# A change to a kernel

A Trainium2 kernel in Tile. Each change is traced through the code before it is run; then its result is given, and at the end why.

## The inputs

From the reference program:

~~~python
D_MODEL = 1024
BATCH = 1
SEQ = 512
DEPTH = 1
M_HEADS = 4
M_DV = 128
M_DQK = 64
M_CHUNK = 64
M_CONV = 4
A_HEADS = 8
A_DH = 64
IDX_HEADS = 8
IDX_DIM = 64
TOPK_MAX = 256
Q_BLOCK = 128
REL_BUCKETS = 32
REL_MAX_DIST = 128
D_FF = 2816
FFN_CONV = 3
EPS = 1e-6
M_WIDTH = M_HEADS * M_DV
A_WIDTH = A_HEADS * A_DH
D_MIX = M_WIDTH + A_WIDTH
IN_SIZES = (M_HEADS * M_DQK, M_HEADS * M_DQK, M_WIDTH, M_WIDTH, M_HEADS, M_HEADS,
            A_WIDTH, A_WIDTH, A_WIDTH, IDX_HEADS * IDX_DIM, IDX_DIM, IDX_HEADS)
D_IN = 2 * M_HEADS * M_DQK + 2 * M_WIDTH + 2 * M_HEADS + 3 * A_WIDTH + IDX_HEADS * IDX_DIM + IDX_DIM + IDX_HEADS
_first_inputs = first_inputs
_narrow_inputs = first_inputs
CHUNK = 64
SUB_CHUNK = 16
HG_DK = 128
HG_HEADS = D_MODEL // HG_DK
HG_DV = D_MODEL // HG_HEADS
HG_FD = HG_HEADS * HG_DK
HG_DI = HG_HEADS * HG_DV
LB_TAIL_LOGIT = 2.0
GM_BLOCK = 128
GM_WIDTH = D_MODEL
GM_GROUPS = 8
GM_CG = GM_WIDTH // GM_GROUPS
LN_EPS = 1e-5
RMS_EPS = 1e-6
def setup_inputs(seed=0):
    out = dict(first_inputs(seed))
    for name, value in second_inputs(seed + 1).items():
        if name != "x":
            out[name + "_2"] = value
    for name, value in third_inputs(seed + 2).items():
        if name != "x":
            out[name + "_3"] = value
    return out
def setup_inputs(seed=0):
    import zlib
    import numpy as np
    out = dict(_drawn_inputs(seed))
    spreads = {}
    factors = {'pool_scale_3': 3.314}
    for name, (base, spread) in spreads.items():
        noise = np.random.default_rng([zlib.crc32(name.encode()), seed]).standard_normal(out[name].shape)
        drawn = base * np.exp(spread * noise) if base else spread * noise
        out[name] = __import__('jax').numpy.asarray(drawn.astype(out[name].dtype))
    for name, factor in factors.items():
        out[name] = (out[name] * factor).astype(out[name].dtype)
    return out
~~~

## The kernel

This version passes the check below. Parts that the changes do not touch are left out, as marked.

~~~python
import math
from contextlib import ExitStack
import numpy as np
import concourse.bass as bass
import concourse.tile as tile
from concourse import mybir
from concourse._compat import with_exitstack
from concourse.masks import make_identity
F32 = mybir.dt.float32
F32R = mybir.dt.float32r
I32 = mybir.dt.int32
U32 = mybir.dt.uint32
AF = mybir.ActivationFunctionType
ALU = mybir.AluOpType
AX = mybir.AxisListType
P = 128
S = 512
D = 1024
NT = S // P
KT = D // P
NEG = -1.0e30
GONE = -3.0e38
D_FF = 2816
N_EXP = 32
class Env:
    BANKS = {"gemm": 4, "aux": 3, "hold": 1}
    def __init__(self, ctx, tc):
        self.tc, self.nc = tc, tc.nc
        nc = self.nc
        self.cst = ctx.enter_context(tc.tile_pool(name="cst", bufs=1))
        self.wl = ctx.enter_context(tc.tile_pool(name="wl", bufs=3))
        self.wh = ctx.enter_context(tc.tile_pool(name="wh", bufs=2))
        self.wo = ctx.enter_context(tc.tile_pool(name="wo", bufs=2))
        self.psp = ctx.enter_context(tc.tile_pool(name="ps", bufs=4, space=bass.MemoryType.PSUM))
        self.dram = ctx.enter_context(tc.tile_pool(name="dr", bufs=1, space=bass.MemoryType.DRAM))
        self.ident = self.cst.tile([P, P], F32, name="ident")
        make_identity(nc, self.ident)
        self.half = self.cst.tile([P, 1], F32, name="half")
# ... lines 39 to 42 left out
    def ring(self, nm, dt=F32):
        pools = self.rings[nm]
        pool, tag = pools[self.at[nm] % len(pools)]
        self.at[nm] += 1
        return pool.tile([P, 4, 512], dt, tag=tag, name=self.name(nm))
    def widen(self, ctx, **more):
        before = self.rings
        self.rings = dict(before)
        for nm, n in more.items():
            self.rings[nm] = before[nm] + [(ctx.enter_context(self.tc.tile_pool(name=self.name(nm), bufs=n)), nm)] * n
        self.at = dict.fromkeys(before, 0)
        def back():
            self.rings, self.at = before, dict.fromkeys(before, 0)
        ctx.callback(back)
    def name(self, s):
        self.n += 1
        return f"{s}_{self.n}"
    def ps(self, s, tag="aux"):
        return self.psp.tile([P, 512], F32, tag=tag, name=self.name(s), bufs=self.BANKS[tag])
    def weights(self, srcs, nk, n):
        nc = self.nc
        land = self.ring("wl")
        for dst, src in srcs(land):
            nc.sync.dma_start(dst, src)
        hi = self.ring("wh", F32R)
        lo = self.ring("wo", F32R)
        nc.scalar.activation(hi[:, :nk, :n], land[:, :nk, :n], AF.Copy)
        nc.vector.tensor_tensor(lo[:, :nk, :n], land[:, :nk, :n], hi[:, :nk, :n].bitcast(F32), op=ALU.subtract)
        return hi, lo
    def wblock(self, w, k0, nk, c0, n):
        src = w[k0 * P:(k0 + nk) * P, c0:c0 + n].rearrange("(k p) n -> p k n", p=P)
        return self.weights(lambda land: [(land[:, :nk, :n], src)], nk, n)
    def split(self, hi, lo, src, scale=None):
        nc = self.nc
        if scale is None:
            nc.scalar.activation(hi, src, AF.Copy)
            nc.vector.tensor_tensor(lo, src, hi.bitcast(F32), op=ALU.subtract)
        else:
            nc.scalar.activation(hi, src, AF.Copy, scale=scale)
            nc.vector.scalar_tensor_tensor(lo, src, scale, hi.bitcast(F32), op0=ALU.mult, op1=ALU.subtract)
    def slot(self, nm, dt=F32):
        return self.act.tile([P, 4, 512], dt, tag="b8", name=self.name(nm))
    def acts(self, k):
        out = []
        for _ in range((k + 3) // 4):
            hi = self.slot("ah", F32R)
            lo = self.slot("al", F32R)
            out.append((hi, lo))
        return out
    def mm3(self, out, st, mv, first, last):
        mm = self.nc.tensor.matmul
        mm(out, st[0], mv[0], start=first, stop=False)
        mm(out, st[1], mv[0], start=False, stop=False)
        mm(out, st[0], mv[1], start=False, stop=last)
    def gemm_tok(self, xs, K, w, c0, cn, consume):
        for cc in range(c0, c0 + cn, 512):
# ... lines 99 to 113 left out
    def gemm_feat(self, xs, K, w, c0, cn, consume, split=1):
        for cc in range(c0, c0 + cn, 512):
            n = min(512, c0 + cn - cc)
            self.feat_block(xs, K, lambda k0, nk: self.wblock(w, k0, nk, cc, n), n, cc, consume, split)
            split = 1
# ... lines 119 to 138 left out
    def bcast(self, pool, src, n, tag):
        t = pool.tile([P, n], F32, tag=tag, name=self.name(tag))
        self.nc.sync.dma_start(t, src.rearrange("(o n) -> o n", o=1).broadcast_to([P, n]))
        return t
    def transpose_in(self, xs, t, src, k=KT):
        for g in range(0, k, 4):
            pt = self.ps("pt").rearrange("p (a b) -> p a b", a=4)
            for j in range(4):
                self.nc.tensor.transpose(pt[:, j, :], src[:, (g + j) * P:(g + j + 1) * P], self.ident)
            hi, lo = xs[g // 4]
            ts = slice(t * P, (t + 1) * P)
            self.split(hi[:, :, ts], lo[:, :, ts], pt)
    def rstd(self, pool, ssq, n, eps, tag):
        nc = self.nc
        shape = list(ssq.shape)
        v = pool.tile(shape, F32, tag=tag + "v", name=self.name(tag))
        r = pool.tile(shape, F32, tag=tag + "r", name=self.name(tag))
        nc.vector.tensor_scalar(v, ssq, 1.0 / n, eps, op0=ALU.mult, op1=ALU.add)
        nc.gpsimd.tensor_tensor(r, v, self.half[:shape[0], :].to_broadcast(shape), op=ALU.pow)
        return r
    def rms(self, pool, x, gain, eps, out, scratch=None):
        nc = self.nc
        ss = pool.tile([P, 1], F32, tag="ss", name=self.name("ss"))
        nc.scalar.activation(out if scratch is None else scratch, x, AF.Square, accum_out=ss)
        r = self.rstd(pool, ss, x.shape[-1], eps, "rs")
        nc.vector.scalar_tensor_tensor(out, x, r, gain, op0=ALU.mult, op1=ALU.mult)
    def layer_norm(self, pool, x, eps, out, tag=""):
        nc = self.nc
        st = pool.tile([P, 2, 6], F32, tag="bn" + tag, name=self.name("bn"))
        for i in range(2):
            nc.vector.bn_stats(st[:, i, :], x[:, i * 512:(i + 1) * 512])
        mv = pool.tile([P, 2], F32, tag="mv" + tag, name=self.name("mv"))
        nc.vector.bn_aggr(mv, st)
        r = self.rstd(pool, mv[:, 1:2], 1, eps, "rs" + tag)
        m = pool.tile([P, 1], F32, tag="nm" + tag, name=self.name("nm"))
        nc.vector.scalar_tensor_tensor(m, mv[:, 0:1], -1.0, r, op0=ALU.mult, op1=ALU.mult)
        nc.scalar.activation(out, x, AF.Identity, bias=m, scale=r)
M_H, M_DQK, M_DV, M_L = 4, 64, 128, 64
A_H = 8
def block1(e, a, res):
# ... lines 179 to 182 left out
    e.act = blk.enter_context(tc.tile_pool(name="act", bufs=6))
    h = e.acts(KT)
    with ExitStack() as ph:
        tmp = ph.enter_context(tc.tile_pool(name="tmp1", bufs=2))
        sm = ph.enter_context(tc.tile_pool(name="sm1", bufs=2))
        gain = e.bcast(tmp, a["norm_mix"][0], D, "gain")
        for t in range(NT):
            xt = tmp.tile([P, D], F32, tag="xt", name=e.name("xt"))
            nc.sync.dma_start(xt, xd[:, t, :])
            y = tmp.tile([P, D], F32, tag="y", name=e.name("y"))
            e.rms(sm, xt, gain, 1e-6, y)
            e.transpose_in(h, t, y)
    with ExitStack() as ph:
        fm = ph.enter_context(tc.tile_pool(name="fm", bufs=12))
        mix = ph.enter_context(tc.tile_pool(name="mix", bufs=1))
        sm = ph.enter_context(tc.tile_pool(name="sm", bufs=2))
        t2p = ph.enter_context(tc.tile_pool(name="t2p", bufs=7))
        def t2(nm):
            return t2p.tile([P, S], F32, tag="t2", name=e.name(nm))
        def small(k0, nk):
            cols = ((0, 1536, 4), (32, 1540, 4), (40, 3656, 8), (64, 3592, 64))
            def srcs(land):
                nc.gpsimd.memset(land[:, :nk, :64], 0.0)
                return [(land[:, :nk, d:d + n],
                         w_in[k0 * P:(k0 + nk) * P, c:c + n].rearrange("(k p) n -> p k n", p=P))
                        for d, c, n in cols]
            return e.weights(srcs, nk, P)
        zs, zi = t2("zs"), t2("zi")
        g1 = mix.tile([P, S], F32, name="g1")
        g2 = mix.tile([P, S], F32, name="g2")
        zf, bc, cc, cx = g2[96:100, :], g1[32:36, :], g1[64:68, :], g1[96:100, :]
        iwt, mtop, emt, wk = g1[0:4, :], g2[0:4, :], g2[32:36, :], g2[64:68, :]
        ib = mix.tile([4, 1], F32, name="ib")
        fb = mix.tile([P, 1], F32, name="fb")
        nc.sync.dma_start(ib, a["i_bias"].rearrange("o h -> h o"))
        nc.sync.dma_start(fb[32:36, :], a["f_bias"].rearrange("o h -> h o"))
        def got_small(c, m, pz):
            nc.scalar.activation(zs, pz, AF.Copy)
            nc.vector.tensor_scalar(zi[0:4, :], pz[0:4, :], ib, None, op0=ALU.add)
            nc.vector.tensor_scalar(zf, pz[32:36, :], fb[32:36, :], None, op0=ALU.add)
        e.feat_block(h, KT, small, P, 0, got_small)
        def keep(dst):
            def f(c, m, pz):
                q = fm.tile([P, S], F32, tag="fm", name=e.name("fm"))
                nc.scalar.activation(q, pz, AF.Copy)
                dst.append(q)
            return f
        kn = mix.tile([P, 1], F32, name="kn")
        for i in range(2):
            nc.sync.dma_start(kn[i * 64:(i + 1) * 64, :], a["idx_k_norm"].rearrange("o h -> h o"))
        iw = mix.tile([P, NT, 8], F32, name="iw")
        kx = mix.tile([P, S], F32, name="kx")
        kss = sm.tile([P, NT], F32, tag="kss", name="kss")
# ... lines 236 to 241 left out
        for t in range(NT):
            scr = sm.tile([P, 64], F32, tag="scr", name=e.name("scr"))
# ... lines 244 to 246 left out
        for t in range(NT):
            kd = sm.tile([P, 2, 64], F32, tag="kd", name=e.name("kd"))
# ... lines 249 to 251 left out
        nc.scalar.activation(kx, pk2, AF.Copy, scale=kn)
        rb = mix.tile([32, A_H], F32, name="rb")
# ... lines 254 to 260 left out
        rrd = e.dram.tile([A_H, 384], F32, name="rrd")
# ... lines 262 to 266 left out
        strip = mix.tile([P, A_H, 256], F32, name="strip")
        for hh in range(0, A_H, 2):
            sk = t2("sk")
            nc.sync.dma_start(sk.rearrange("p (h j) -> p h j", h=2),
                              bass.AP(tensor=rrd.tensor, offset=rrd.offset + 384 * hh, ap=[[1, P], [384, 2], [1, 256]]))
            pk = e.ps("pk")
            nc.tensor.matmul(pk, back, sk, start=True, stop=True)
            nc.scalar.activation(strip[:, hh:hh + 2, :], pk.rearrange("p (h j) -> p h j", h=2), AF.Copy)
        cm = mix.tile([P, P], F32, name="cm")
# ... lines 276 to 281 left out
        def chunks(v):
            return v.rearrange("p (c l) -> p c l", l=M_L)
# ... lines 284 to 295 left out
        gl = mix.tile([4, 8], F32, name="gl")
        nc.vector.tensor_copy(gl, chunks(bc)[:, :, M_L - 1])
        ml = mix.tile([4, 8], F32, name="ml")
        nc.vector.tensor_tensor(ml, gl, chunks(cx)[:, :, M_L - 1], op=ALU.add)
        mm = mix.tile([4, 9], F32, name="mm")
# ... lines 301 to 308 left out
        gm = mix.tile([4, 8], F32, name="gm")
# ... lines 310 to 312 left out
        dec = mix.tile([4, 8], F32, name="dec")
        nc.vector.tensor_tensor(dec, gm, mm[:, 0:8], op=ALU.add)
        nc.scalar.activation(dec, dec, AF.Exp)
        sel2 = mix.tile([4, 2, P], F32, name="sel2")
# ... lines 317 to 320 left out
        sel1 = mix.tile([4, 4, P], F32, name="sel1")
# ... lines 322 to 324 left out
        gt = mix.tile([P, 3, NT, 4], F32, name="gt")
# ... lines 326 to 333 left out
        dcol = mix.tile([P, 2, 8], F32, name="dcol")
        nc.vector.tensor_copy(dcol, pd[:, :16].rearrange("p (j c) -> p j c", j=2))
        cmT = mix.tile([P, P], F32, name="cmT")
# ... lines 337 to 341 left out
        for qt in range(1, NT):
            n = (qt + 1) * P
            sc = mix.tile([P, n], F32, name=f"sc{qt}")
            for hh in range(8):
                p0 = 64 * (hh % 2)
                pi = e.ps("pi")
                nc.tensor.matmul(pi[:, :n], iq[hh // 2][p0:p0 + 64, qt * P:(qt + 1) * P], kx[p0:p0 + 64, :n],
                                 start=True, stop=True)
                r = t2("ir")
                nc.scalar.activation(r[:, :n], pi[:, :n], AF.Relu, scale=0.125)
                if hh == 0:
                    nc.vector.tensor_scalar(sc, r[:, :n], iw[:, qt, 0:1], None, op0=ALU.mult)
# ... lines 354 to 356 left out
            for rd in range(16):
                m8 = sm.tile([P, 8], F32, tag="m8", name=e.name("m8"))
# ... lines 359 to 365 left out
        ag = res.tile([P, 2, NT, 512], F32, tag="res", name="ag")
        av, go = ag[:, 0], ag[:, 1]
        def got_av(t, c, n, pz):
            nc.scalar.activation(av[:, t, :], pz, AF.Copy)
        e.gemm_tok(h, KT, w_in, 2568, 512, got_av)
        at = {}
        def logits(qt, hh):
# ... lines 373 to 376 left out
            if hh == 0:
                at["rs", qt] = sm.tile([P, A_H], F32, tag="rs8", name=e.name("rs"))
# ... lines 379 to 381 left out
            bm = sm.tile([P, 256], F32, tag="bm", name=e.name("bm"))
# ... lines 383 to 388 left out
            nm = sm.tile([P, 1], F32, tag="nm", name=e.name("nm"))
            nc.vector.tensor_reduce(nm, lg[:, :n], axis=AX.X, op=ALU.max, negate=True)
            nc.scalar.activation(lg[:, :n], lg[:, :n], AF.Exp, bias=nm, accum_out=at["rs", qt][:, hh:hh + 1])
            at["lg", qt, hh] = lg
        def turned(qt, hh):
            n = (qt + 1) * P
            lg = at.pop(("lg", qt, hh))
            pp = e.ps("pp")
            for j in range(qt + 1):
                nc.tensor.transpose(pp[:, j * P:(j + 1) * P], lg[:, j * P:(j + 1) * P], e.ident)
            pt = t2("pt")
            nc.scalar.activation(pt[:, :n], pp[:, :n], AF.Copy)
            at["pt", qt, hh] = pt
        def valued(qt, hh):
# ... lines 403 to 410 left out
            ri = sm.tile([P, A_H], F32, tag="ri", name=e.name("ri"))
            nc.vector.reciprocal(ri, at["rs", qt])
            ha = sm.tile([P, 512], F32, tag="ha", name=e.name("ha"), bufs=2)
# ... lines 414 to 416 left out
        def attend(n0, n1):
            for n in range(n0, n1):
                for step, late in ((logits, 0), (turned, 2), (valued, 3)):
                    if 0 <= n - late < 32:
                        step(*divmod(n - late, A_H))
                m = n - 5
                if m >= 0 and m % A_H == A_H - 1:
                    e.transpose_in(cat[1:], m // A_H, at.pop(("ha", m // A_H)), 4)
        cat = [None] + e.acts(4)
        attend(0, 37)
        cw = mix.tile([P, 4, 4], F32, name="cw")
        cb = mix.tile([P, 4], F32, name="cb")
# ... lines 429 to 432 left out
        def got_qk(c, m, pz):
            f = len(mqk)
            y = fm.tile([P, S], F32, tag="fm", name=e.name("fm"))
            nc.scalar.activation(y, pz, AF.Identity, bias=cb[:, f:f + 1], scale=cw[:, f, 3:4])
            for j in range(1, 4):
                nc.vector.scalar_tensor_tensor(y[:, j:], pz[:, :S - j], cw[:, f, 3 - j:4 - j], y[:, j:],
                                               op0=ALU.mult, op1=ALU.add)
            nc.scalar.activation(y, y, AF.Silu)
            mqk.append(y)
        e.gemm_feat(h, KT, w_in, 0, 512, got_qk)
        vx = mix.tile([P, NT, 4, 130], F32, name="vx")
        nc.vector.memset(vx[:, :, :, 128:130], 1.0)
        def got_v(t, c, n, pz):
            nc.scalar.activation(vx[:, t, :, 0:128], pz.rearrange("p (h v) -> p h v", h=4), AF.Copy)
        e.gemm_tok(h, KT, w_in, 512, 512, got_v)
        mg = e.bcast(mix, a["mlstm_norm"][0], 512, "mg")
        def got_o(t, c, n, pz):
            nc.scalar.activation(go[:, t, :], pz, AF.Sigmoid)
            nc.vector.tensor_tensor(go[:, t, :], go[:, t, :], mg, op=ALU.mult)
# ... lines 452 to 454 left out
        for j in range(2):
            piw = e.ps("piw")
            nc.tensor.matmul(piw, sel2[:, j, :], iwt, start=True, stop=True)
            q = fm.tile([P, S], F32, tag="fm", name=e.name("fm"))
# ... lines 459 to 461 left out
        def states(t):
            pw = e.ps("pw")
            wkt = sm.tile([P, 4, 64], F32, tag="wkt", name=e.name("wkt"))
# ... lines 465 to 468 left out
            for c in (2 * t, 2 * t + 1):
# ... lines 470 to 472 left out
                for j in range(2):
# ... lines 474 to 477 left out
                    s1 = sm.tile([P, 130], F32, tag=f"st{j}", name=e.name("st"), bufs=4)
# ... lines 479 to 501 left out
        def outputs(t):
            ex = ct.pop(("ex", t))
            hm = t2("hm")
            dn = sm.tile([P, 4], F32, tag="dn", name=e.name("dn"))
            pn = [e.ps("pn", "gemm") for _ in range(2)]
            for hh in range(4):
                p0 = 64 * (hh % 2)
                o = pn[hh % 2][:, (hh // 2) * 130:(hh // 2) * 130 + 130]
                nc.tensor.matmul(o, ex[:, hh, :], vx[:, t, hh, :], start=True, stop=False, skip_group_check=True)
                for i in range(2):
                    c = 2 * t + i
                    if c:
                        nc.tensor.matmul(o[i * 64:(i + 1) * 64, :],
                                         qs[hh // 2][p0:p0 + 64, t * P + i * 64:t * P + i * 64 + 64],
                                         st[hh // 2, c - 1][p0:p0 + 64, :], start=False, stop=True, skip_group_check=True)
            ab4 = sm.tile([P, 4], F32, tag="ab4", name=e.name("ab4"))
            for i in range(2):
# ... lines 519 to 522 left out
            ss = sm.tile([P, 4], F32, tag="ss4", name=e.name("ss4"))
# ... lines 524 to 542 left out
        x = res.tile([P, NT, D], F32, tag="res", name="xres")
        for t in range(NT):
            nc.sync.dma_start(x[:, t, :], xd[:, t, :])
        def add_x(t, cs, pz):
            nc.vector.tensor_tensor(x[:, t, cs], x[:, t, cs], pz, op=ALU.add)
        out_proj(e, cat, a["w_out"][0], 1, add_x, lambda t: None)
    with ExitStack() as ph:
        hid = ph.enter_context(tc.tile_pool(name="hid", bufs=1))
        tmp = ph.enter_context(tc.tile_pool(name="tmp2", bufs=2))
        sm = ph.enter_context(tc.tile_pool(name="sm2", bufs=2))
        NF = D_FF // P
        gain = e.bcast(tmp, a["norm_ffn"][0], D, "gain")
        h = e.acts(KT)
        for t in range(NT):
            y = tmp.tile([P, D], F32, tag="y", name=e.name("y"))
            e.rms(sm, x[:, t, :], gain, 1e-6, y)
            e.transpose_in(h, t, y)
        fw = hid.tile([P, 2 * NF, 3], F32, name="fw")
        fb = hid.tile([P, 2 * NF], F32, name="fbias")
        rows = tmp.tile([2 * NF, 4, P], F32, name="rows")
# ... lines 563 to 569 left out
        hd = hid.tile([P, NF, S], F32, name="hd")
        def conv(f, pz):
            y = tmp.tile([P, S], F32, tag="cy", name=e.name("cy"), bufs=4)
            nc.scalar.activation(y, pz, AF.Identity, bias=fb[:, f:f + 1], scale=fw[:, f, 2:3])
            for j in range(1, 3):
                nc.vector.scalar_tensor_tensor(y[:, j:], pz[:, :S - j], fw[:, f, 2 - j:3 - j], y[:, j:],
                                               op0=ALU.mult, op1=ALU.add)
            return y
        def got_gate(c, m, pz):
            f = c // P
            y = conv(f, pz)
            nc.scalar.activation(hd[:, f, :], y, AF.Silu)
        def got_val(c, m, pz):
            f = c // P
            y = conv(f, pz)
            nc.gpsimd.tensor_tensor(hd[:, f - NF, :], hd[:, f - NF, :], y, op=ALU.mult)
# ... lines 586 to 594 left out
        def done(t):
            y = tmp.tile([P, D], F32, tag="y", name=e.name("y"))
            e.rms(sm, x[:, t, :], gain, 1e-6, x[:, t, :], y)
        def add(t, cs, pz):
            nc.vector.tensor_tensor(x[:, t, cs], x[:, t, cs], pz, op=ALU.add)
# ... lines 600 to 602 left out
class Ada:
    def __init__(self, e, a):
        nc = e.nc
        self.e, self.a = e, a
        self.cond = e.cst.tile([P, KT], F32, name="cond")
        nc.sync.dma_start(self.cond, a["c_2"][0].rearrange("(k p) -> p k", p=P))
        nc.scalar.activation(self.cond, self.cond, AF.Silu)
        self.one = e.cst.tile([P, 1], F32, name="one")
        nc.vector.memset(self.one, 1.0)
        e.mod = e.dram.tile([1, 6 * D], F32, name="mod")
    def step(self, pool, i):
        e, nc, a = self.e, self.e.nc, self.a
        cs = slice(i * 512, (i + 1) * 512)
        acc = pool.tile([P, 512], F32, tag="ada", name=e.name("ada"))
# ... lines 617 to 627 left out
        row = pool.tile([1, 512], F32, tag="row", name=e.name("row"))
# ... lines 629 to 651 left out
HG = 8
ALPHA = float(2.0 ** 0.25)
def block2(e, a, x, res):
    nc, tc = e.nc, e.tc
    w_in = a["w_in_2"][0]
    xsp = e.dram.tile([S, D], F32, name="xsp")
    xv = xsp.rearrange("(t p) d -> p t d", p=P)
    blk = ExitStack()
    e.act = blk.enter_context(tc.tile_pool(name="b8", bufs=12))
    def modulated(x, shift, scale, keep):
        h = e.acts(KT)
        with ExitStack() as ph:
            tmp = ph.enter_context(tc.tile_pool(name=e.name("tmp"), bufs=2))
            sm = ph.enter_context(tc.tile_pool(name=e.name("sm"), bufs=2))
            sh = e.bcast(tmp, e.mod[0, shift * D:(shift + 1) * D], D, "sh")
            sc = e.bcast(tmp, e.mod[0, scale * D:(scale + 1) * D], D, "sc")
            for t in range(NT):
                if keep is not None:
                    nc.sync.dma_start(keep[:, t, :], x[:, t, :])
                y = tmp.tile([P, D], F32, tag="y", name=e.name("y"))
# ... lines 672 to 678 left out
    with ExitStack() as ph:
        hp = ph.enter_context(tc.tile_pool(name="hp", bufs=1))
        t2p = ph.enter_context(tc.tile_pool(name="ht2", bufs=6))
        sm = ph.enter_context(tc.tile_pool(name="hsm", bufs=2))
        def t2(nm):
            return t2p.tile([P, S], F32, tag="t2", name=e.name(nm))
        lg = hp.tile([P, 2, HG], F32, name="lg")
        nc.sync.dma_start(lg, a["hgrn_lb_logits_2"].rearrange("r (h p) -> p r h", p=P))
        mx = hp.tile([P, HG], F32, name="mx")
# ... lines 688 to 692 left out
        lb = hp.tile([P, HG], F32, name="lb")
        nc.vector.tensor_tensor(lb, lg[:, 0, :], mx, op=ALU.mult)
        lc = hp.tile([P, HG], F32, name="lc")
        nc.vector.tensor_scalar(lc, lb, -1.0, 1.0, op0=ALU.mult, op1=ALU.add)
        nw = e.bcast(hp, a["hgrn_norm_w_2"][0], P, "nw")
        rst = hp.tile([P, 8, 64], F32, name="rst2")
        nc.gpsimd.memset(rst, 1.0)
        nc.gpsimd.memset(rst[:, :, 0:1], 0.0)
        cau = hp.tile([P, P], F32, name="cau")
# ... lines 702 to 706 left out
        for i in range(2):
            z = hp.tile([P, NT, P], F32, name=f"sct{i}")
            nc.gpsimd.memset(z, 0.0)
            sct.append(z)
        ks = hp.tile([P, 5, S], F32, name="ks")
        nc.gpsimd.memset(ks, 0.0)
        rf = []
        for i in range(2):
            z = hp.tile([P, 8, 5], F32, name=f"rf{i}")
# ... lines 716 to 718 left out
        go2 = res.tile([P, 2, NT, 512], F32, tag="res", name="go2")
        for g in range(2):
# ... lines 721 to 726 left out
            def got_q(c, m, pz):
                nc.scalar.activation(q[:, (c - c_q - o) // P, :], pz, AF.Silu)
            e.gemm_feat(u, KT, w_in, c_q + o, 512, got_q, 1 if g else 2)
            def got_v(t, c, n, pz):
                nc.scalar.activation(v[:, t, :], pz, AF.Copy)
            e.gemm_tok(u, KT, w_in, c_i + o, 512, got_v)
            def got_f(c, m, pz):
                j = (c - c_f - o) // P
                hd = g * 4 + j
                nc.scalar.activation(cu[:, j, :], pz, AF.Sigmoid)
                nc.vector.tensor_scalar(cu[:, j, :], cu[:, j, :], lc[:, hd:hd + 1], lb[:, hd:hd + 1],
                                        op0=ALU.mult, op1=ALU.add)
# ... lines 739 to 741 left out
            def got_g(t, c, n, pz):
                nc.scalar.activation(go[:, t, :], pz, AF.Silu)
                gv = go[:, t, :].rearrange("p (h c) -> p h c", h=4)
                nc.vector.tensor_tensor(gv, gv, nw[:, None, :].to_broadcast([P, 4, P]), op=ALU.mult)
            e.gemm_tok(u, KT, w_in, c_g + o, 512, got_g)
            for j in range(4):
# ... lines 748 to 769 left out
                dc = sm.tile([P, 8], F32, tag="dc", name=e.name("dc"))
# ... lines 771 to 787 left out
                for t in range(NT):
                    ts = slice(t * P, (t + 1) * P)
                    vt = v[:, t, j * P:(j + 1) * P]
                    nc.tensor.matmul(po[:, ts], sc[:, t, :], vt, start=True, stop=False, skip_group_check=True)
                    for i in range(2):
                        c = 2 * t + i
                        p0 = 64 * i
                        if c:
                            nc.tensor.matmul(po[p0:p0 + 64, ts], qe[:, c * 64:(c + 1) * 64], st,
                                             start=False, stop=True, skip_group_check=True)
                        if c == 7:
                            break
                        pu = e.ps("pu")
                        nc.tensor.matmul(pu[:, :P], kt[p0:p0 + 64, ts], vt[p0:p0 + 64, :], start=True, stop=True)
                        s1 = sm.tile([P, P], F32, tag="hs", name=e.name("hs"), bufs=6)
# ... lines 803 to 808 left out
                ss = sm.tile([P, NT], F32, tag="hss", name=e.name("hss"))
# ... lines 810 to 821 left out
    with ExitStack() as ph:
        gp = ph.enter_context(tc.tile_pool(name="gp", bufs=1))
        tmp = ph.enter_context(tc.tile_pool(name="gt", bufs=2))
        sm = ph.enter_context(tc.tile_pool(name="gsm", bufs=2))
        ws = gp.tile([P, 8, P], F32, name="ws")
        nc.sync.dma_start(ws, a["gmlp_ws_2"][0].rearrange("g t s -> t g s"))
        wt = gp.tile([P, 8, P], F32, name="wt")
# ... lines 829 to 834 left out
        bs = gp.tile([P, 8], F32, name="bs")
# ... lines 836 to 840 left out
        st6 = sm.tile([P, NT, 2, 6], F32, tag="st6", name="st6")
        def got_zv(t, c, n, pz):
            i = (c - c_v) // 512
            nc.scalar.activation(vv[i][:, t, :], pz, AF.Gelu)
            nc.vector.bn_stats(st6[:, t, i, :], vv[i][:, t, :])
        e.gemm_tok(u, KT, w_in, c_v, D, got_zv)
        def got_zu(t, c, n, pz):
            i = (c - c_u) // 512
            nc.scalar.activation(uu[i][:, t, :], pz, AF.Gelu)
        e.gemm_tok(u, KT, w_in, c_u, D, got_zu)
        for t in range(NT):
            mv = sm.tile([P, 2], F32, tag="mv", name=e.name("mv"))
# ... lines 853 to 868 left out
        bg = gp.tile([P, 2, KT], F32, name="bg")
        nc.sync.dma_start(bg, a["b_gate_2"][0].rearrange("r (k p) -> p r k", p=P))
        gate = [[], []]
        def got_gate(r, c0):
            gate[r] = [e.slot("gate") for _ in range(2)]
            def f(c, m, pz):
                j = (c - c0) // P
                nc.scalar.activation(gate[r][j // 4][:, j % 4, :], pz, AF.Sigmoid, bias=bg[:, r, j:j + 1])
            return f
        e.gemm_feat(u, KT, w_in, c_a, D, got_gate(0, c_a))
        def got_a(c, m, pz):
            gg = gate[0][c // 512][:, c % 512 // P, :]
            nc.vector.tensor_tensor(gg, gg, pz, op=ALU.mult)
# ... lines 882 to 888 left out
        def got_b(c, m, pz):
            i, j = c // 512, c % 512 // P
            gg = gate[1][i][:, j, :]
            nc.vector.tensor_tensor(gg, gg, pz, op=ALU.mult)
            nc.gpsimd.tensor_tensor(gg, gg, gate[0][i][:, j, :], op=ALU.add)
            e.split(mx[i][0][:, j, :], mx[i][1][:, j, :], gg)
        e.gemm_feat(gm, KT, a["w_proj_b_2"][0], 0, D, got_b)
        x = res.tile([P, NT, D], F32, tag="res", name="xres")
# ... lines 897 to 902 left out
    e.act = blk.enter_context(tc.tile_pool(name="b8f", bufs=6))
    u = modulated(x, 3, 4, None)
    w_f = a["w_ffn_in_2"][0]
    with ExitStack() as ph:
        hidp = ph.enter_context(tc.tile_pool(name="hid2", bufs=1))
        tmp = ph.enter_context(tc.tile_pool(name="ft", bufs=2))
        NF = D_FF // P
        hd = hidp.tile([P, NF, S], F32, name="hd2")
        def got_ga(c, m, pz):
            nc.scalar.activation(hd[:, c // P, :], pz, AF.Silu)
        def got_up(c, m, pz):
            f = c // P - NF
            nc.vector.tensor_tensor(hd[:, f, :], hd[:, f, :], pz, op=ALU.mult)
# ... lines 916 to 929 left out
    def product(t, c, k0, ws):
        if (t, c) not in acc:
            acc[t, c] = e.ps("po", "aux" if c and lent == 1 else "gemm")
        (xh, xl), (hi, lo) = xs[k0 // 4], ws
        ts = slice(t * P, (t + 1) * P)
        for k in range(4):
            e.mm3(acc[t, c], (xh[:, k, ts], xl[:, k, ts]), (hi[:, k, :], lo[:, k, :]), k0 + k == 0, k0 + k == KT - 1)
        if k0:
            add(t, slice(c, c + 512), acc[t, c])
            if c:
                done(t)
# ... lines 941 to 949 left out
def deepnorm(e, tc, x, w, b, product, gain, after=None):
    nc = e.nc
    with ExitStack() as ph:
        tmp = ph.enter_context(tc.tile_pool(name=e.name("dn"), bufs=1))
        sm = ph.enter_context(tc.tile_pool(name=e.name("dns"), bufs=2))
        wb = e.bcast(tmp, w, D, "dnw")
        bb = e.bcast(tmp, b, D, "dnb")
        def add(t, cs, pz):
            xt = x[:, t, cs]
            if gain is None:
                nc.vector.scalar_tensor_tensor(xt, xt, ALPHA, pz, op0=ALU.mult, op1=ALU.add)
            else:
                y = sm.tile([P, 512], F32, tag="dy", name=e.name("dy"))
                nc.vector.tensor_tensor(y, gain[:, cs], pz, op=ALU.mult)
                nc.vector.scalar_tensor_tensor(xt, xt, ALPHA, y, op0=ALU.mult, op1=ALU.add)
        def done(t):
            xt = x[:, t, :]
            e.layer_norm(sm, xt, 1e-5, xt)
            nc.vector.tensor_tensor(xt, xt, wb, op=ALU.mult)
            nc.gpsimd.tensor_tensor(xt, xt, bb, op=ALU.add)
            if after is not None:
                after(t)
        product(add, done)
TOPK = 4
LIM, SW = 7.0, 1.702
def block3(e, a, x, res, out):
    nc, tc = e.nc, e.tc
    with tc.tile_pool(name="mc", bufs=1) as cp:
        with ExitStack() as ctx:
            with tc.tile_pool(name="rt", bufs=2) as tmp:
                m = Moe(e, a, x, res, cp, tmp)
                with tc.using_default_side("right"):
                    mixer3(e, a, x, m)
                    m.room(ctx)
            m.run(out)
        m.crowded(out)
def mixer3(e, a, x, moe):
    nc, tc = e.nc, e.tc
    blk = ExitStack()
    e.act = blk.enter_context(tc.tile_pool(name="b8c", bufs=10))
    with ExitStack() as ph:
        pp = ph.enter_context(tc.tile_pool(name="p3", bufs=1))
        tmp = ph.enter_context(tc.tile_pool(name="t3", bufs=2))
# ... lines 993 to 996 left out
        cols = pp.tile([P, 4, 4], F32, name="cols")
        rows = pp.tile([16, P], F32, name="rows")
# ... lines 999 to 1003 left out
        pm = pp.tile([P, 4, P], F32, name="pm")
        nc.sync.dma_start(pm, a["pool_mix_3"][0].rearrange("g c d -> c g d"))
        rc = pp.tile([P, 4, 16], F32, name="rc")
# ... lines 1007 to 1014 left out
        def keep(dst, c0):
            def f(c, m, pz):
                nc.scalar.activation(dst[:, (c - c0) // P, :], pz, AF.Copy)
            return f
        e.gemm_feat(xt, KT, w_in, 1024, 512, keep(cg, 1024), 2)
        e.gemm_feat(xt, KT, w_in, 512, 512, keep(bg, 512))
        def got_v(c, m, pz):
            f = (c - 1536) // P
            u, y = cg[:, f, :], tmp.tile([P, S], F32, tag="cy", name=e.name("cy"))
            nc.vector.tensor_tensor(u, u, pz, op=ALU.mult)
            nc.vector.tensor_scalar(y, u, cols[:, 2, f:f + 1], None, op0=ALU.mult)
            for j in (1, 2):
                nc.vector.scalar_tensor_tensor(y[:, j:], u[:, :S - j], cols[:, 2 - j, f:f + 1], y[:, j:],
                                               op0=ALU.mult, op1=ALU.add)
            nc.gpsimd.tensor_tensor(y, y, bg[:, f, :], op=ALU.mult)
            e.split(cat[1][0][:, f, :], cat[1][1][:, f, :], y)
        e.gemm_feat(xt, KT, w_in, 1536, 512, got_v)
        def got_pool(c, m, pz):
            g = c // P
            w = 2 << g
            v = tmp.tile([P, S], F32, tag="pv", name=e.name("pv"))
            nc.scalar.activation(v, pz, AF.Copy)
            s, h = v, 1
            while h < w:
                n = tmp.tile([P, S], F32, tag="pd", name=e.name("pd"))
# ... lines 1040 to 1045 left out
            py = e.ps("py")
# ... lines 1047 to 1052 left out
class Moe:
    def __init__(self, e, a, x, res, cp, tmp):
        self.e, self.a, self.x, self.res, self.cp, self.tmp = e, a, x, res, cp, tmp
        nc, E = e.nc, N_EXP
        self.xd = e.dram.tile([S, D], F32, name="x3d")
        self.yd = e.dram.tile([S + P, D], F32, name="yd")
        self.pd = e.dram.tile([S, D], F32, name="pd")
        self.rw = tmp.tile([P, KT, E], F32, tag="rw", name="rw", bufs=1)
        nc.sync.dma_start(self.rw, a["router_w_3"][0].rearrange("(k p) n -> p k n", p=P))
        self.rb = e.bcast(tmp, a["router_b_3"][0], E, "rb")
        self.upper = cp.tile([P, P], F32, name="upper")
        self.ones = cp.tile([P, P], F32, name="ones")
# ... lines 1065 to 1068 left out
        self.ie = tmp.tile([P, E], F32, tag="ie", name="ie", bufs=1)
        def iota(t, pattern, base=0, channel=0):
            nc.gpsimd.iota(t, pattern=pattern, base=base, channel_multiplier=channel,
                           allow_small_or_imprecise_dtypes=True)
        iota(self.ie, [[1, E]])
        self.slot1 = cp.tile([P, P], F32, name="slot1")
        iota(self.slot1, [[1, P]], base=1)
        self.spare = cp.tile([P, 1], F32, name="spare")
        iota(self.spare, [[0, 1]], base=-S, channel=-1)
        self.tge = cp.tile([P, NT, E, 3], F32, name="tge")
        nc.gpsimd.memset(self.tge, 1.0)
        iota(self.tge[:, :, :, 0], [[P, NT], [0, E]], channel=1)
        self.pos1 = cp.tile([P, E, NT], F32, name="pos1")
        self.gT = cp.tile([E, S], F32, name="gT")
        self.mask = cp.tile([P, NT, E], F32, name="mask")
        self.bgu = cp.tile([P, 2 * D], F32R, name="bgu")
# ... lines 1085 to 1093 left out
        self.sel = cp.tile([P, E], F32R, name="sel")
# ... lines 1095 to 1097 left out
    def project(self, pool):
        e, nc, a = self.e, self.e.nc, self.a
        hi, lo = e.ring("wh", F32R)[:, :2, :], e.ring("wo", F32R)[:, :2, :]
        for t in range(NT):
            pt = pool.tile([P, S], F32, tag="cy", name=e.name("pt"))[:, :256]
# ... lines 1103 to 1108 left out
        def got(t, c, n, pz):
            y = pool.tile([P, S], F32, tag="pv", name=e.name("py"))
            nc.scalar.activation(y, pz, AF.Copy)
            nc.sync.dma_start(self.pd[t * P:(t + 1) * P, c:c + n], y)
        e.gemm_tok([(hi, lo)], 2, a["ple_proj_3"][0], 0, D, got)
    def route(self, t):
        e, nc, x, tmp, mask = self.e, self.e.nc, self.x, self.tmp, self.mask
        E = N_EXP
        nc.sync.dma_start(self.xd[t * P:(t + 1) * P, :], x[:, t, :])
        xt = tmp.tile([P, KT, P], F32, tag="xt", name=e.name("xt"), bufs=1)
# ... lines 1119 to 1126 left out
        lg = tmp.tile([P, E], F32, tag="lg", name=e.name("lg"))
        nc.vector.tensor_tensor(lg, pl[:, :E], self.rb, op=ALU.add)
        m8 = tmp.tile([P, 8], F32, tag="m8", name=e.name("m8"))
        i8 = tmp.tile([P, 8], U32, tag="i8", name=e.name("i8"))
        nc.vector.max(m8, lg)
        nc.vector.max_index(i8, m8, lg)
        fi = tmp.tile([P, TOPK], F32, tag="fi", name=e.name("fi"))
        nc.vector.tensor_copy(fi, i8[:, :TOPK])
        hot = tmp.tile([P, TOPK, E], F32, tag="hot", name=e.name("hot"))
        nc.vector.tensor_tensor(hot, self.ie[:, None, :].to_broadcast([P, TOPK, E]),
                                fi[:, :, None].to_broadcast([P, TOPK, E]), op=ALU.is_equal)
        nc.vector.tensor_reduce(mask[:, t, :], hot.rearrange("p k e -> p e k"), axis=AX.X, op=ALU.add)
        pp = e.ps("pp")
        for s in range(t):
            nc.tensor.matmul(pp[:, :E], self.ones, mask[:, s, :], start=s == 0, stop=False)
        nc.tensor.matmul(pp[:, :E], self.upper, mask[:, t, :], start=t == 0, stop=True)
        nc.vector.scalar_tensor_tensor(self.pos1[:, :, t], pp[:, :E], 1.0, mask[:, t, :], op0=ALU.add, op1=ALU.mult)
        nm = tmp.tile([P, 1], F32, tag="nm", name=e.name("nm"))
        nc.vector.tensor_scalar(nm, m8[:, 0:1], -1.0, None, op0=ALU.mult)
        sx = tmp.tile([P, 1], F32, tag="sx", name=e.name("sx"))
        gt = tmp.tile([P, TOPK], F32, tag="gt", name=e.name("gt"))
        nc.scalar.activation(gt, m8[:, :TOPK], AF.Exp, bias=nm, accum_out=sx)
        nc.vector.reciprocal(sx, sx)
        nc.vector.tensor_scalar(gt, gt, sx, None, op0=ALU.mult)
        hr = tmp.tile([P, TOPK, E], F32, tag="hr", name=e.name("hr"), bufs=1)
        nc.vector.tensor_tensor(hr, hot, gt[:, :, None].to_broadcast([P, TOPK, E]), op=ALU.mult)
        ge = self.tge[:, t, :, 1]
        nc.vector.tensor_reduce(ge, hr.rearrange("p k e -> p e k"), axis=AX.X, op=ALU.add)
    def routed(self):
        e, nc, E = self.e, self.e.nc, N_EXP
        for t in range(NT):
            pg = e.ps("pg")
            nc.tensor.transpose(pg[:E, :P], self.tge[:, t, :, 1], e.ident)
            nc.vector.tensor_copy(self.gT[:, t * P:(t + 1) * P], pg[:E, :P])
        pn = e.ps("pn")
        for t in range(NT):
            nc.tensor.matmul(pn[:, :E], self.ones, self.mask[:, t, :], start=t == 0, stop=t == NT - 1)
        most = self.cp.tile([1, 1], F32, name="most")
        nc.vector.tensor_reduce(most, pn[0:1, :E], axis=AX.X, op=ALU.max)
        self.count = self.cp.tile([1, E + 1], I32, name="count")
        nc.vector.tensor_copy(self.count[:, :E], pn[0:1, :E])
        nc.vector.tensor_copy(self.count[:, E:], most)
    def slots(self, pos, tge):
        e, nc, wp = self.e, self.e.nc, self.wp
        hot = wp.tile([P, NT, P], F32, tag="u", name=e.name("hot"))
        nc.vector.tensor_tensor(hot, self.slot1[:, None, :].to_broadcast([P, NT, P]),
                                pos[:, :, None].to_broadcast([P, NT, P]), op=ALU.is_equal)
        pi = e.ps("pi")
        for t in range(NT):
            nc.tensor.matmul(pi[:, :3], hot[:, t, :], tge[:, t, :], start=t == 0, stop=t == NT - 1)
        src = wp.tile([P, 1], I32, tag="src", name=e.name("src"))
        nc.vector.tensor_copy(src, pi[:, 0:1])
        xg = wp.tile([P, D], F32, tag="xg", name=e.name("xg"))
        nc.gpsimd.indirect_dma_start(out=xg, out_offset=None, in_=self.xd,
                                     in_offset=bass.IndirectOffsetOnAxis(ap=src[:, :1], axis=0))
        gate = wp.tile([P, 1], F32, tag="gate", name=e.name("gate"), bufs=4)
        nc.vector.tensor_copy(gate, pi[:, 1:2])
        free = wp.tile([P, 1], F32, tag="free", name=e.name("free"))
        nc.vector.scalar_tensor_tensor(free, pi[:, 2:3], 1.0, self.spare, op0=ALU.subtract, op1=ALU.mult)
        dst = wp.tile([P, 1], I32, tag="dst", name=e.name("dst"), bufs=4)
        nc.vector.tensor_tensor(dst, free, pi[:, 0:1], op=ALU.add)
        return xg, gate, dst
    def turn(self, pool, src, nm, scale=None):
        e, nc = self.e, self.e.nc
        pt = e.ps("pt").rearrange("p (a b) -> p a b", a=4)
        for j in range(4):
            nc.tensor.transpose(pt[:, j, :], src[:, j * P:(j + 1) * P], e.ident)
        both = pool.tile([P, 2, 4, P], F32R, tag=nm, name=e.name(nm), bufs=4 if nm == "x" else 3)
        hi, lo = both[:, 0], both[:, 1]
        e.split(hi, lo, pt, scale)
        return hi, lo
    def glu(self, pg, pu):
        e, nc = self.e, self.e.nc
        g = self.wp.tile([P, 512], F32, tag="g", name=e.name("g"))
        nc.vector.tensor_scalar(g, pg, LIM, None, op0=ALU.min)
        nc.scalar.activation(g, g, AF.Silu, scale=SW)
        u = self.wp.tile([P, 512], F32, tag="u", name=e.name("u"))
        nc.vector.tensor_scalar(u, pu, LIM, -LIM, op0=ALU.min, op1=ALU.max)
        nc.vector.scalar_tensor_tensor(g, u, 1.0, g, op0=ALU.add, op1=ALU.mult)
        return g
    def room(self, ctx):
        self.wp = ctx.enter_context(self.e.tc.tile_pool(name=self.e.name("mw"), bufs=2))
        self.e.widen(ctx, wl=2, wh=3, wo=3)
    def run(self, out):
        e, nc = self.e, self.e.nc
        def take(i):
            return self.slots(self.pos1[:, i, :], self.tge[:, :, i, :])
        def turn_x(xg):
            return [self.turn(self.wp, xg[:, g * 512:(g + 1) * 512], "x") for g in range(2)]
        def turn_h(g):
            return self.turn(self.wp, g, "h", 1.0 / SW)
        took = {0: take(0)}
        xs = turn_x(took[0][0])
        took[1] = take(1)
        self.routed()
        bd = self.wp.tile([P, D], F32, tag="y", name="bd", bufs=1)[:N_EXP, :]
        nc.sync.dma_start(bd, self.a["b_down_3"][0])
        for t in range(NT):
            self.biased(t, bd)
        for i in range(N_EXP + 1):
            more = i < N_EXP
            if more:
                g0 = self.up(i, xs, 0)
            if i:
                self.down(i - 1, [h0, turn_h(g1)], *took[i - 1][1:])
# ... lines 1232 to 1238 left out
        self.rows = self.res.tile([P, 4, D], F32, tag="res", name="rows")
# ... lines 1240 to 1242 left out
    def up(self, i, xs, f):
# ... lines 1244 to 1246 left out
        for c in (f * 512, D + f * 512):
            p = e.ps("pgu", "gemm")
            nc.tensor.matmul(p, self.sel[:2 * N_EXP, i:i + 1].to_broadcast([2 * N_EXP, P]), self.bgu[:2 * N_EXP, c:c + 512],
                             start=True, stop=False)
            for k0 in (0, 4):
                hi, lo = e.wblock(w, k0, 4, c, 512)
                xh, xl = xs[k0 // 4]
                for k in range(4):
                    e.mm3(p, (xh[:, k, :], xl[:, k, :]), (hi[:, k, :], lo[:, k, :]), False, k0 + k == 7)
            acc.append(p)
        return self.glu(*acc)
    def down(self, i, hs, gate, dst):
        e, nc = self.e, self.e.nc
        w = self.a["w_down_3"][0, i]
        y = self.wp.tile([P, D], F32, tag="y", name=e.name("y"), bufs=1)
# ... lines 1262 to 1271 left out
    def crowded(self, out):
        e, nc, tc, a, x = self.e, self.e.nc, self.e.tc, self.a, self.x
        cd = e.dram.tile([1, N_EXP], I32, name="cd")
        self.posd = e.dram.tile([N_EXP, P, NT], F32, name="posd")
        self.ged = e.dram.tile([N_EXP, S], F32, name="ged")
        most = nc.values_load(self.count[0:1, N_EXP:], min_val=0, max_val=S)
        with tc.If(most > P):
# ... lines 1279 to 1281 left out
            with tc.For_i(0, N_EXP, 1) as i, ExitStack() as ph:
                pool = ph.enter_context(tc.tile_pool(name="cr", bufs=1))
                cnt = pool.tile([1, 1], I32, name="cnt")
                nc.sync.dma_start(cnt, cd[:, bass.ds(i, 1)])
                n = nc.values_load(cnt[0:1, 0:1], min_val=0, max_val=S)
                for r in range(1, NT):
# ... lines 1288 to 1292 left out
    def rest(self, i, r):
        e, nc, tc, a, x = self.e, self.e.nc, self.e.tc, self.a, self.x
        one = bass.ds(i, 1)
        with ExitStack() as ph:
            self.wp = ph.enter_context(tc.tile_pool(name=f"cw{r}", bufs=2))
            pos = self.wp.tile([P, NT], F32, tag="pos", name=e.name("pos"))
            nc.sync.dma_start(pos, self.posd[one].rearrange("o p t -> p (o t)"))
            tge = self.wp.tile([P, NT, 3], F32, tag="tge", name=e.name("tge"))
            nc.vector.tensor_copy(tge, self.tge[:, :, 0, :])
            nc.sync.dma_start(tge[:, :, 1], self.ged[one].rearrange("o (t p) -> p (o t)", p=P))
            nc.vector.tensor_scalar(pos, pos, -float(r * P), None, op0=ALU.add)
            xg, gate, dst = self.slots(pos, tge)
            xt = [self.flip(xg[:, g * 512:(g + 1) * 512]) for g in range(2)]
            def product(w, src, c, bias):
                b = self.wp.tile([P, 512], F32, tag="cb", name=e.name("cb"))
# ... lines 1308 to 1310 left out
                for k0 in (0, 4):
# ... lines 1312 to 1314 left out
                    for k in range(4):
                        nc.tensor.matmul(p, src[k0 // 4][:, k, :], land[:, k, :], start=k0 + k == 0, stop=k0 + k == 7)
                if bias is None:
                    return p
# ... lines 1319 to 1325 left out
            y = self.wp.tile([P, D], F32, tag="y", name=e.name("y"))
# ... lines 1327 to 1331 left out
    def add_rows(self, dst, y):
        self.e.nc.gpsimd.indirect_dma_start(out=self.yd, out_offset=bass.IndirectOffsetOnAxis(ap=dst[:, :1], axis=0),
                                            in_=y, in_offset=None, compute_op=ALU.add)
    def flip(self, src):
        e, nc = self.e, self.e.nc
        out = self.wp.tile([P, 4, P], F32, tag="flip", name=e.name("flip"), bufs=5)
        pt = e.ps("pt").rearrange("p (a b) -> p a b", a=4)
        for j in range(4):
            nc.tensor.transpose(pt[:, j, :], src[:, j * P:(j + 1) * P], e.ident)
        nc.scalar.activation(out, pt, AF.Copy)
        return out
    def biased(self, t, bd):
        e, nc, x = self.e, self.e.nc, self.x
        for c in range(2):
            pb = e.ps("pb")
            cs = slice(c * 512, (c + 1) * 512)
            nc.tensor.matmul(pb, self.gT[:, t * P:(t + 1) * P], bd[:, cs], start=True, stop=True)
            nc.vector.scalar_tensor_tensor(x[:, t, cs], x[:, t, cs], ALPHA, pb, op0=ALU.mult, op1=ALU.add)
        nc.sync.dma_start(self.yd[t * P:(t + 1) * P, :], x[:, t, :])
    def row(self, i, nm):
        self.e.nc.sync.dma_start(self.rows[:, i, :], self.a[nm].broadcast_to([P, D]))
    def ple(self, out):
# ... lines 1354 to 1358 left out
        def norm(z, i, eng):
            e.layer_norm(wp, z, 1e-5, z, str(i))
            nc.vector.tensor_tensor(z, z, rows[:, i, :], op=ALU.mult)
            eng.tensor_tensor(z, z, rows[:, i + 1, :], op=ALU.add)
        def first(t):
            z = zs[t] = wp.tile([P, D], F32, tag="h" if t < 3 else "y", name=e.name("z"), bufs=3 if t < 3 else 1)
            nc.sync.dma_start(z, self.yd[t * P:(t + 1) * P, :])
            norm(z, 0, nc.vector)
            xs[t] = [self.turn(wp, z[:, g * 512:(g + 1) * 512], "x") for g in range(2)]
        def gate(t):
            z = zs[t]
            pj = wp.tile([P, D], F32, tag="xg", name=e.name("pj"))
            nc.sync.dma_start(pj, self.pd[t * P:(t + 1) * P, :])
            for c in (0, 512):
                cs = slice(c, c + 512)
                pz = e.ps("pz", "gemm")
                nc.tensor.matmul(pz, self.sel[64:, 0:1].to_broadcast([64, P]), self.bgu[64:, cs], start=True, stop=False)
                for k in range(KT):
                    (xh, xl), (hi, lo) = xs[t][k // 4], w[c, k // 4 * 4]
                    j = k % 4
                    e.mm3(pz, (xh[:, j, :], xl[:, j, :]), (hi[:, j, :], lo[:, j, :]), False, k == KT - 1)
                g = wp.tile([P, 512], F32, tag="g", name=e.name("g"))
                nc.scalar.activation(g, pz, AF.Sigmoid)
                nc.vector.tensor_tensor(g, g, pj[:, cs], op=ALU.mult)
                nc.vector.scalar_tensor_tensor(z[:, cs], z[:, cs], ALPHA, g, op0=ALU.mult, op1=ALU.add)
        def last(t):
            norm(zs[t], 2, nc.gpsimd if t < NT - 1 else nc.vector)
            nc.sync.dma_start(out[t * P:(t + 1) * P, :], zs[t])
# ... lines 1387 to 1395 left out
def rel_hot():
    d = np.maximum(255 - np.arange(384), 0)
    large = 16 + (np.log(np.maximum(d, 1).astype(np.float32) / np.float32(16)) / np.float32(math.log(8))
                  * np.float32(16)).astype(np.int32)
    b = np.where(d < 16, d, np.minimum(large, 31))
    hot = np.zeros((32, 384), np.float32)
    hot[b, np.arange(384)] = 1.0
    hot[31] -= 1.0
    return hot
def load_x(e, a, pool):
    x = pool.tile([P, NT, D], F32, tag="res", name="xres")
    src = a["x"][0].rearrange("(t p) d -> p t d", p=P)
    for t in range(NT):
        e.nc.sync.dma_start(x[:, t, :], src[:, t, :])
    return x
@with_exitstack
def tile_blocks(ctx, tc, a, out, stages=(1, 2, 3)):
    e = Env(ctx, tc)
    res = ctx.enter_context(tc.tile_pool(name="res", bufs=1))
    x = block1(e, a, res) if 1 in stages else load_x(e, a, res)
    if 2 in stages:
        if 1 not in stages:
            with tc.tile_pool(name="adat", bufs=2) as tmp:
# ... lines 1419 to 1426 left out
INPUTS = [
# ... lines 1428 to 1435 left out
def kernel(**inputs):
    import concourse.bacc as bacc
    from concourse.bass_utils import run_bass_kernel_spmd
    nc = bacc.Bacc("TRN2", target_bir_lowering=False, num_devices=1)
    arrays = {n: np.ascontiguousarray(inputs[n]) for n in INPUTS}
    arrays["rel_hot"] = rel_hot()
    a = {n: nc.dram_tensor(n, v.shape, mybir.dt.from_np(v.dtype), kind="ExternalInput").ap() for n, v in arrays.items()}
    out = nc.dram_tensor("out", (1, S, D), F32, kind="ExternalOutput").ap()
    with tile.TileContext(nc) as tc:
        tile_blocks(tc, a, out)
    r = run_bass_kernel_spmd(nc, [arrays], core_ids=[0])
    return r.results[0]["out"]
~~~

## The check

Each version is built for the chip and then run in the instruction-level simulator with its race detector on. The run must end, and the outputs must be finite and agree with the reference within bounds. A version can fail by a data race, a semaphore race, a deadlock, NaN or inf, wrong values, a read of memory that it has not written, or a refusal by the build. The simulator fills memory that was never written with NaN and refuses most reads of bytes that still belong to an earlier tile. Tile gives a tile its slot at its first write; tiles of one tag take their slots in the order in which the code first writes them, while other ready work may be reordered; a deadlock over slots is found when the kernel is built. The race detector takes semaphore waits and drains, with what follows from them, as order. Queue order serves between TensorE's matmuls and transposes, except in the row-tile case below; on another engine it does not order a compute instruction's write after an earlier compute instruction's read, whatever the distance. It also counts as data races, when nothing orders them, two engines on one PSUM bank and 32-partition quadrant, reads included; two matmuls from different row tiles of one tiling mode into one bank and quadrant; and two Pool instructions in which different Q7 cores both read or both write the same 16 partitions, the cores being counted from each operand's start partition. A wait on an engine's compute instruction covers its earlier compute instructions. Most reads of SBUF or PSUM bytes last written under another tensor's name are refused, padding included.

## Change 1, to the kernel above

~~~diff
--- before.py
+++ after.py
@@ -1175,10 +1175,12 @@
         for t in range(NT):
             nc.tensor.matmul(pi[:, :3], hot[:, t, :], tge[:, t, :], start=t == 0, stop=t == NT - 1)
         src = wp.tile([P, 1], I32, tag="src", name=e.name("src"))
-        nc.vector.tensor_copy(src, pi[:, 0:1])
+        nc.vector.tensor_scalar(src, pi[:, 2:3], -1000.0, 1000.0, op0=ALU.mult, op1=ALU.add)
+        nc.vector.tensor_tensor(src, src, pi[:, 0:1], op=ALU.add)
         xg = wp.tile([P, D], F32, tag="xg", name=e.name("xg"))
+        nc.vector.memset(xg,0.0)
         nc.gpsimd.indirect_dma_start(out=xg, out_offset=None, in_=self.xd,
-                                     in_offset=bass.IndirectOffsetOnAxis(ap=src[:, :1], axis=0))
+                                     in_offset=bass.IndirectOffsetOnAxis(ap=src[:, :1], axis=0), bounds_check=S - 1, oob_is_err=False)
         gate = wp.tile([P, 1], F32, tag="gate", name=e.name("gate"), bufs=4)
         nc.vector.tensor_copy(gate, pi[:, 1:2])
         free = wp.tile([P, 1], F32, tag="free", name=e.name("free"))
~~~

### Trace

1. The diff has one hunk, in `slots`.
   - `src` was a copy of `pi[:, 0:1]`. It becomes `pi[:, 2:3] * -1000 + 1000` written to the I32 tile `src`, then `src + pi[:, 0:1]` in place.
   - `xg`, tag "xg", [P, 1024] F32, gains a VectorE memset to 0.0 before the gather.
   - The gather gains `bounds_check=S - 1, oob_is_err=False`. No tag, pool, bank or shape changes.

2. What `pi` holds. `hot[p, t, s]` is 1 where `pos1` equals s+1. The matmul sums over tokens, so row s of `pi` is (token index, gate, 1) for the token in slot s, or (0, 0, 0) for an empty slot. `tge` is memset to 1.0, channel 0 is the iota `[[P, NT], [0, E]]` with channel 1, which is token t*128+p, and channel 1 is the gate. So column 2 is the occupancy, 1 or 0.

3. Values of `src`. Occupied, token 300: 1*-1000+1000 = 0, then 0+300 = 300. Occupied, token 511: 511, equal to the bound S-1 = 511 and so inside it. Empty: 1000+0 = 1000, above 511. Could a rounding put an index off? The matmul here uses plain F32 operands, exactly as for the old index, and column 2 is a sum of one product 1*1. VectorE computes in fp32, exact below 2^24. `free` already multiplies `(pi[:, 2:3] - 1)` by values up to 639 in magnitude and feeds an integer row. Exact 0 and 1 give exact results.

4. Operand legality. The first instruction reads one PSUM tensor with two immediates and writes I32 in SBUF. The second reads `src` (I32, SBUF) and `pi[:, 0:1]` (F32, PSUM): mixed dtypes on `tensor_tensor`. Is that accepted? The `dst` line has F32 with F32 to I32, so it is not the same mix. The Trainium skill's VectorE page says integer operands are converted to fp32 inside. Only one input is in PSUM, within the one-PSUM-input limit. In place with equal patterns, element by element, is sound. Only one SBUF input, starting at partition 0, so no quadrant mismatch.

5. Order among the new instructions. The second reads `src` after the first wrote it on the same engine; that read-after-write needs a semaphore, and Tile records and emits it. The memset of `xg` (VectorE) and the gather (GpSimd queue DMA) are write-after-write on one tile; Tile tracks the gather's `out=xg` and puts a wait. `xg` has two slots; the memset is now its first write, taking the slot. Could the slot order deadlock? `take(i+1)` writes `xg` while the older one has been read by `turn_x`; the memset sits in code exactly before the gather, so the first-write order in tag "xg" is unchanged.

6. Out-of-bounds rows. With `oob_is_err=False` an index of 1000 is to be skipped, leaving the zero row from the memset. Does the bound work in rows? The index offset is on axis 0 of `self.xd`, [512, 1024], so S-1 is the last row. If skipped, row s of `xg` is 0, finite. If clamped instead, it would be token 511's row, also finite.

7. Effect on results. Empty slots formerly gathered token 0's row. Their gate is 0, and `dst` is (0-1)*spare + 0, where `spare` is -(512+p), so 512+p: the spare rows of `yd`, [640, 1024]. `ple` loads `yd[t*P:(t+1)*P]` for t < 4 only. The body of `down` is partly left out, but a zero `xs` gives finite values: through `up` the bias stands, and `glu` clips it. Thus nothing reaches tokens.

8. The second caller, `rest`. It calls `slots(pos, tge)` with `pos` less r*P. Tokens not routed have pos1 0, giving negatives, never equal to 1..128. Its `tge` takes channel 0 and 2 from expert 0, where they are the same for all experts. Same occupancy, so the same logic. The memset in `rest` sits in a pool with two bufs under the If; Tile orders it likewise.

9. PSUM and space. `pi` is read by one more VectorE instruction, in the same bank, on the same engine as `gate`, `free` and `dst`; the TensorE write is ordered before them, and the aux slot is released after all. No bytes are added in SBUF. Memset on VectorE against GpSimd work touches no shared bytes without a wait.

10. Weighing. The riskiest new access is the gather with skipped rows, whose uncovered bytes are closed by `nc.vector.memset(xg,0.0)` over all of [P, D]; the mixed-dtype add is the lesser risk, closed by fp32 conversion on load. Forecast: the version should pass.

Verdict before the run: it passes the check (chance of passing: 88 in 100).

### Result

The version passed the check.

## Why change 1 passed

A near version was refused by the build:

~~~text
ValueError: I-13226: both tensor inputs of this Vector instruction are in PSUM, and the engine takes the second as zeros. Copy one of them to SBUF first
  line 1449, in kernel: r = run_bass_kernel_spmd(nc, [arrays], core_ids=[0])
~~~

From that version to this one:

~~~diff
--- before.py
+++ after.py
@@ -1176,5 +1176,4 @@
             nc.tensor.matmul(pi[:, :3], hot[:, t, :], tge[:, t, :], start=t == 0, stop=t == NT - 1)
         src = wp.tile([P, 1], I32, tag="src", name=e.name("src"))
-        nc.vector.scalar_tensor_tensor(src, pi[:, 2:3], -1000.0, pi[:, 0:1], op0=ALU.mult, op1=ALU.add)
         nc.vector.tensor_scalar(src, pi[:, 2:3], -1000.0, 1000.0, op0=ALU.mult, op1=ALU.add)
         nc.vector.tensor_tensor(src, src, pi[:, 0:1], op=ALU.add)
~~~

The place where it could most easily have broken is the new index arithmetic, because both ingredients are columns of the PSUM tile `pi`. The rule, on the Trainium skill's PSUM page and repeated in the near version's message, is that a VectorE instruction takes at most one tensor input from PSUM. The near version had a `scalar_tensor_tensor` reading `pi[:, 2:3]` and `pi[:, 0:1]` together, and the build refused it: "both tensor inputs of this Vector instruction are in PSUM". Here the first instruction, `tensor_scalar`, reads only `pi[:, 2:3]` and leaves its result in `src` in SBUF. Then `nc.vector.tensor_tensor(src, src, pi[:, 0:1], op=ALU.add)` has one input in each memory.

The values hold as well. An occupied slot gives 0 plus its token, 0 to 511; an empty one gives 1000, above `S - 1`. In the first round the 32 experts have 32 × 128 = 4096 slots for at most 512 × 4 = 2048 choices, so at least 2048 are empty and the bound is used in every run. `nc.vector.memset(xg,0.0)` gives finite rows where the gather likely skips. Empty slots have gate 0 and `dst` 512 to 639, past the token rows.

On a chip. No chip run of this version is shown, and a pass in the simulator leaves that open.

The trace in hindsight. The forecast was right. Step 4 decided it: it counted one PSUM input per new VectorE instruction, which is what separates this version from the refused one. Step 4's doubt about an I32 with an F32 input is settled for the build and the simulator. Step 6's doubt, skipped or clamped, stays open, since both give finite rows. The pass shows only that an index of 1000 is not an error. Step 5's order in the main loop and step 7's use of the gate in `down` and of `yd` in `ple` rest partly on left-out lines.

To carry over. When a VectorE change combines two columns of one PSUM tile, count the PSUM tensor inputs of each instruction, pointer scalars apart, and see that none takes two, for instance by letting one value reach SBUF first. For a bounded gather, also check which instruction fills rows it may skip.
